# A change to a kernel

A Trainium2 kernel in raw Bass. Each change is traced through the code before it is run; then its result is given, and at the end why.

## The inputs

From the reference program:

~~~python
D_MODEL = 1024
BATCH = 1
SEQ = 512
DEPTH = 2
CHUNK = 64
HGRN_BLOCK = 16
SB_BLOCK = 128
N_EVEN = (DEPTH + 1) // 2
N_ODD = DEPTH // 2
A_HEADS = 4
A_DK = 128
A_DV = 128
A_QK = A_HEADS * A_DK
A_V = A_HEADS * A_DV
B_HEADS = 4
B_HD = 128
B_WIDTH = B_HEADS * B_HD
P_EVEN = 2 * A_QK + 2 * A_V + 3 * B_WIDTH
MIX_EVEN = A_V + B_WIDTH
C_HEADS = 8
C_DQK = 64
C_DV = 128
C_QK = C_HEADS * C_DQK
C_V = C_HEADS * C_DV
C_CONV = 4
P_ODD = 2 * C_QK + 2 * C_V + 2 * C_HEADS
FFN_DIM = 2816
FFN_CONV = 3
EPS = 1e-6
DEPTH_2 = 1
HEAD_DIM = 64
N_HEADS = D_MODEL // HEAD_DIM
N_HEADS_A = N_HEADS // 2
N_HEADS_B = N_HEADS - N_HEADS_A
DILATED_CONFIGS = ((128, 1), (512, 4), (2048, 16))
BLOCK = 128
KV_RANK = D_MODEL // 8
IDX_HEADS = 8
IDX_DIM = 64
IDX_SCALE = (IDX_HEADS * IDX_DIM) ** -0.5
TOPK_MAX = 256
D_FF = -(-8 * D_MODEL // (3 * 256)) * 256
D_IN = sum(SPLITS)
_drawn_inputs = setup_inputs
def setup_inputs(seed=0):
    out = dict(first_inputs(seed))
    for name, value in second_inputs(seed + 1).items():
        if name != "x":
            out[name + "_2"] = value
    return out
def setup_inputs(seed=0):
    import zlib
    import numpy as np
    out = dict(_drawn_inputs(seed))
    spreads = {}
    factors = {'norm_mix_g': 4.187,
     'norm_ffn_g': 4.337,
     'hgrn_norm_g': 7.382,
     'odd_conv_b': 7.48,
     'odd_norm_g': 8.0,
     'ffn_conv_b': 5.152,
     'b_ada_2': 3.361,
     'g_attn_2': 3.771,
     'kv_norm_g_2': 8.0,
     'g_ffn_2': 8.0,
     'g_final_2': 2.791}
    for name, (base, spread) in spreads.items():
        noise = np.random.default_rng([zlib.crc32(name.encode()), seed]).standard_normal(out[name].shape)
        drawn = base * np.exp(spread * noise) if base else spread * noise
        out[name] = jnp.asarray(drawn.astype(out[name].dtype))
    for name, factor in factors.items():
        out[name] = (out[name] * factor).astype(out[name].dtype)
    return out
~~~

## The kernel

This version passes the check below. Parts that the changes do not touch are left out, as marked.

~~~python
from contextlib import ExitStack
import numpy as np
import concourse.bass as bass
from concourse import mybir
F32 = mybir.dt.float32
F32R = mybir.dt.float32r
U8 = mybir.dt.uint8
ALU = mybir.AluOpType
ACT = mybir.ActivationFunctionType
ds = bass.ds
P = 128
D = 1024
T = 512
KT = D // P
NTB = T // P
FF = 2816
FT = FF // P
EPS = 1e-6
CHUNK = 1024
RAW = 2
SPL = 4
TRI = sum(T - P * i for i in range(NTB))
NEG = -1e30
TAKEN = -3e38
TOPK = min(256, T // 4)
N_HEADS = 16
COLS = [("c", 8), ("c2", 8), ("ada_b", 144), ("norm_mix_g", 16), ("norm_ffn_g", 16), ("hgrn_g", 4),
        ("oconv_w", 32), ("oconv_b", 8), ("onorm_g", 8), ("fconv_w", 132), ("fconv_b", 44),
        ("final_g", 8), ("g_attn", 8), ("kv_g", 1), ("g_ffn", 8), ("g_final", 8), ("eps", 1), ("gate_b", 2)]
COL = {}
NCOL = 0
# ... lines 32 to 34 left out
PHASES = [("even_in", 28, (7, 7, 7, 7)), ("even_out", 8, (2, 2, 2, 2)), ("ffn0", 44, (11, 11, 11, 11)),
          ("down0", 24, (2, 2, 2, 2)), ("odd_in", 24, (6, 6, 6, 6)), ("odd_out", 8, (2, 2, 2, 2)),
          ("ffn1", 44, (11, 11, 11, 11)), ("down1", 24, (2, 2, 2, 2)), ("idx_in", 6, (2, 2, 1, 1)),
          ("attn_in", 16, (4, 4, 4, 4)), ("attn_out", 8, (2, 2, 2, 2)), ("ffn2", 44, (11, 11, 11, 11)),
          ("down2", 24, (2, 2, 2, 2))]
N0, G0 = {}, {}
NCHUNK = 0
_g = (1, 1, 1, 1)
for _name, _n, _u in PHASES:
    N0[_name], G0[_name] = NCHUNK, _g
    NCHUNK += _n
    _g = tuple(a + b for a, b in zip(_g, _u))
ADA_FIRST = 4
ADA_GROUPS = 36
ADA_DIRECT = 1
ADA_BODIES = ADA_GROUPS - ADA_FIRST
DOWN = (8, 8, 6)
OFF_I = [0, 512, 1024, 896]
OFF_J = [896, 1024, 512, 0]
BANK_I = [(0, 0), (1, 0), (2, 0), (1, 384)]
BANK_J = [(1, 384), (2, 0), (1, 0), (0, 0)]
def slopes():
    s = 2.0 ** (-8.0 * (np.arange(N_HEADS, dtype=np.float32) + 1.0) / N_HEADS)
    return [float(v) for v in s[0::2]], [float(v) for v in s[1::2]]
SLOPE_A, SLOPE_B = slopes()
QLI = [0, 1, 2, 3, 4, 6, 7, 8]
IDX_SCALE = 512.0 ** -0.5
GW = 40
CONST = [("ident", 128), ("ones", 128), ("neg_incl", 128), ("neg_ones", 128), ("after", 128),
         ("neg", 128), ("zero", 128), ("dist", 512), ("logmult", 512), ("sel", 1024), ("selcol", 64)]
CST = {}
NCONST = 0
# ... lines 67 to 69 left out
NMASK = 11
# ... lines 71 to 97 left out
class Link:
    def __init__(self, eng, sem):
        self.eng, self.sem, self.n = eng, sem, 0
    def __call__(self, ins):
        ins.then_inc(self.sem, 1)
        self.n = self.n + 1
        self.eng.wait_ge(self.sem, self.n)
    def inside(self, i, per):
        self.base = self.n
        self.n = self.base + i * per
    def left(self, count, per):
        self.n = self.base + count * per
def build(nc, x_in, wstream, adastream, cols_in, const_in, mask_in, gatew_in, wiw_in, wuk_in, wuv_in, out):
    with ExitStack() as ctx:
        def sem(name):
            return ctx.enter_context(nc.semaphore(name))
        def sb(name, shape, dt=F32, where=ctx):
            return where.enter_context(nc.sbuf_tensor(name, shape, dt))
        X = sb("x_res", [P, KT, T])
        raw = sb("w_raw", [P, RAW, CHUNK])
        whi = [sb(f"w_hi{s}", [P, CHUNK], F32R) for s in range(SPL)]
        wlo = [sb(f"w_lo{s}", [P, CHUNK], F32R) for s in range(SPL)]
        ada_raw = sb("ada_raw", [P, 2, CHUNK])
        ada_acc = sb("ada_acc", [P, 512])
# ... lines 122 to 135 left out
        G = [ctx.enter_context(nc.psum_tensor(f"gemm{i}", [P, T], F32)) for i in range(4)]
        M = [ctx.enter_context(nc.psum_tensor(f"mix{i}", [P, T], F32)) for i in range(4)]
# ... lines 138 to 140 left out
        def const(name, n=128, rows=P):
            return cst[0:rows, CST[name]:CST[name] + n]
        def col(name, i=0, n=1):
            return cols[:, ds(COL[name] + i, n)]
# ... lines 145 to 152 left out
        with ExitStack() as r:
            E1 = sb("e_e1", [P, 2, TRI], F32, r)
            PP = sb("e_pp", [P, 2, TRI], F32, r)
            AO = sb("e_aoff", [P, 4, 768], F32, r)
            QP = sb("e_qp", [P, 4, T], F32, r)
            KP = sb("e_kp", [P, 4, T], F32, r)
            AD = sb("e_adiag", [P, 4, T], F32, r)
            KK = sb("e_k", [P, 4, T], F32, r)
            PT = sb("e_pt", [P, 20, T], F32, r)
            VT = sb("e_vt", [P, 2, NTB, T], F32, r)
            HG = work
        with ExitStack() as r:
            NUM = sb("o_num", [P, 8, T], F32, r)
            OE = sb("o_e", [P, 2, TRI], F32, r)
            OW = sb("o_w", [P, 2, TRI], F32, r)
            QK = sb("o_qk", [P, 8, T], F32, r)
            OG = sb("o_og", [P, 8, T], F32, r)
            OV = sb("o_v", [P, NTB, D], F32, r)
# ... lines 171 to 173 left out
            GI = sb("o_gi", [8, T], F32, r)
            GF = sb("o_gf", [8, T], F32, r)
            GA = sb("o_ga", [8, T], F32, r)
            GE = sb("o_ge", [8, T], F32, r)
            GB = sb("o_gb", [8, T], F32, r)
            GM = sb("o_gm", [8, T], F32, r)
            SEL = sb("o_sel", [8, 1024], F32, r)
            SELC = sb("o_selcol", [P, 64], F32, r)
            am = sb("o_am", [P, 32], F32, r)
        with ExitStack() as r:
            sb("b_over_h", [P, 2 * KT * T], F32, r)
            T2 = sb("b_t2", [P, 18, T], F32, r)
            VA = sb("b_va", [P, NTB, T], F32, r)
            CT = sb("b_ct", [P, NTB, P], F32, r)
            SC = sb("b_score", [P, TRI], F32, r)
            DL = sb("b_dist", [P, 1024], F32, r)
            BI = sb("b_bias", [P, 2, TRI], F32, r)
            Z = sb("b_z", [P, 2, TRI], F32, r)
            PS = sb("b_pt", [P, TRI], F32, r)
            OL = sb("b_ol", [P, T], F32, r)
# ... lines 194 to 216 left out
        w_hi_done = sem("w_hi_done")
        w_split = sem("w_split")
        pe_done = sem("pe_done")
        gfree = [sem(f"gemm_free{i}") for i in range(4)]
# ... lines 221 to 229 left out
        hhi_ready = sem("h_hi_tiles")
# ... lines 231 to 238 left out
        S = {}
        def sig(name):
            if name not in S:
                S[name] = sem(name)
            return S[name]
        block = ctx.enter_context(nc.Block())
        FILL = {"even_in": 0, "even_out": 1, "ffn0": 2, "odd_in": 3, "odd_out": 4, "ffn1": 5,
                "idx_in": 6, "attn_out": 7, "ffn2": 8}
        @block.sync
        def _(sp):
            sp.dma_start(cols[:], cols_in).then_inc(const_in_sem, 16)
            sp.dma_start(cst[:], const_in[:, 0:CST["dist"]]).then_inc(const_in_sem, 16)
            def ada(a, slot):
                sp.wait_ge(ada_used, a - 1 - 4 * ADA_DIRECT)
                sp.dma_start(ada_raw[:, slot, :], adastream[ds(a, 1)].rearrange("a p n -> p (a n)")).then_inc(ada_loaded[slot], 16)
            def weights(n, slot, wait):
                if wait:
                    sp.wait_ge(w_split, n - RAW + 1)
                sp.dma_start(raw[:, slot, :], wstream[ds(n, 1)].rearrange("a p n -> p (a n)")).then_inc(raw_loaded[slot], 16)
            sp.dma_start(X[:], x_in).then_inc(x_loaded, 16)
# ... lines 259 to 264 left out
            def ahead(begin, end, group):
                with sp.Fori(begin, end) as b:
                    for u in range(4):
                        weights(4 * b + RAW + u, u % RAW, True)
                        if group is not None:
                            ada(4 * b + 4 * (group - begin) + u, u % 2)
# ... lines 271 to 284 left out
        def _(pool):
            def split_at(n, it, u, wait):
                s = u % SPL
                pool.wait_ge(raw_loaded[u % RAW], 16 * (4 // RAW) * it + 16 * (u // RAW) + 16)
                if wait:
                    pool.wait_ge(pe_done, n - SPL + 1)
                    pool.tensor_tensor(pgate[:], pgate[:], pgate[:], ALU.mult)
                pool.tensor_scalar(whi[s][:], raw[:, u % RAW, :], 1.0, 0.0, ALU.mult, ALU.add).then_inc(w_hi_done, 1)
                pool.wait_ge(w_hi_done, n + 1)
                pool.tensor_tensor(wlo[s][:], raw[:, u % RAW, :], whi[s][:].bitcast(F32), ALU.subtract).then_inc(w_split, 1)
            pool.memset(pgate[:], 0.0).then_inc(sig("pool_gate"), 1)
            pool.wait_ge(sig("pool_gate"), 1)
            for u in range(4):
                split_at(u, 0, u, u >= SPL)
            with pool.Fori(1, NCHUNK // 4) as b:
                for u in range(4):
# ... lines 301 to 304 left out
        def _(pe):
            def three(out_ap, w_h, w_l, r_h, r_l, first, last):
                pe.matmul(out_ap, w_h, r_h, start=first, stop=False)
                pe.matmul(out_ap, w_h, r_l, start=False, stop=False)
                return pe.matmul(out_ap, w_l, r_h, start=False, stop=last)
            def mod_direct(q, bank):
                pe.wait_ge(ada_first[q], 64)
                for n in range(4):
                    for k in range(KT):
                        w = ada_early[:, 4 * q + k // 2, (k % 2) * 512 + n * P:(k % 2) * 512 + (n + 1) * P]
                        mm = pe.matmul(bank[:, n:n + 1], w, cact[:, k:k + 1], start=(k == 0), stop=(k == KT - 1))
                mm.then_inc(mod_whole, 1)
            def mod_sum(q, slot=0, early=None):
                if early is None:
                    pe.wait_ge(ada_used, 4 * q + 4 - 4 * ADA_DIRECT)
                    pe.wait_ge(mod_added, q + 1)
                else:
                    pe.wait_ge(ada_used, 4 * early + 4)
                    pe.wait_ge(mod_added, early + 1)
                for n in range(4):
                    acc = sqt[:, 0, n * P:(n + 1) * P] if slot else ada_acc[:, n * P:(n + 1) * P]
                    mm = pe.matmul(modps[:, n:n + 1], acc, const("ones")[:, 0:1], start=True, stop=True)
                mm.then_inc(mod_mm, 1)
            def tile_chunk(n, s, bank, uses):
                pe.wait_ge(w_split, n + 1)
                pe.wait_ge(gfree[bank], uses)
                for k in range(KT):
                    mm = three(G[bank][:], whi[s][:, k * P:(k + 1) * P], wlo[s][:, k * P:(k + 1) * P],
                               Hhi[:, k, :], Hlo[:, k, :], k == 0, k == KT - 1)
                mm.then_inc(pe_done, 1)
            def token_body(n, s0, uses, between=None):
                for u in range(4):
                    if u and between is not None:
                        between(u)
                    s = (s0 + u) % SPL
                    pe.wait_ge(w_split, n + u + 1)
                    for j in range(NTB):
                        if u == 0:
                            pe.wait_ge(gfree[j], uses[j])
                        for kk in range(2):
                            k = 2 * u + kk
                            a, b = Hhi[:, k, j * P:(j + 1) * P], Hlo[:, k, j * P:(j + 1) * P]
                            wh, wl = whi[s][:, kk * T:(kk + 1) * T], wlo[s][:, kk * T:(kk + 1) * T]
                            pe.matmul(G[j][:], a, wh, start=(k == 0), stop=False)
                            pe.matmul(G[j][:], a, wl, start=False, stop=False)
                            mm = pe.matmul(G[j][:], b, wh, start=False, stop=(k == KT - 1))
                    mm.then_inc(pe_done, 1)
            def first_pair(phase, fill):
                pe.wait_ge(w_split, N0[phase] + 2)
                for u in range(2):
                    pe.wait_ge(gfree[u], G0[phase][u])
                for k in range(KT):
                    pe.wait_ge(h_ready, KT * fill + k + 1)
                    for u in range(2):
                        s = (N0[phase] + u) % SPL
                        mm = three(G[u][:], whi[s][:, k * P:(k + 1) * P], wlo[s][:, k * P:(k + 1) * P],
                                   Hhi[:, k, :], Hlo[:, k, :], k == 0, k == KT - 1)
                        if k == KT - 1:
                            mm.then_inc(pe_done, 1)
            def tiles(phase, bodies, done=0, ada=None, ada_bodies=None):
                if done == 0 and phase in FILL:
                    first_pair(phase, FILL[phase])
                    for u in (2, 3):
                        tile_chunk(N0[phase] + u, (N0[phase] + u) % SPL, u, G0[phase][u])
                    if ada is not None:
                        mod_sum(ada)
                    first = 1
                else:
                    first = 0
                split = bodies if ada_bodies is None else ada_bodies
                for begin, end, group in ((first, split, ada), (max(first, split), bodies, None)):
                    if end > begin:
                        with pe.Fori(begin, end) as i:
                            for u in range(4):
                                tile_chunk(4 * i + N0[phase] + 4 * done + u, (N0[phase] + u) % SPL, u, i + G0[phase][u] + done)
                            if group is not None:
                                mod_sum(i + group)
            def down(phase, p_fill, ada=None):
                with pe.Fori(0, 2) as i:
                    c = 0
                    for m in range(4):
                        k = 0
                        pe.wait_ge(gfree[m], i + G0[phase][m])
                        for nk in DOWN:
                            pe.wait_ge(w_split, 12 * i + N0[phase] + c + 1)
                            for kk in range(nk):
                                if m == 0:
                                    pe.wait_ge(p_ready, FT * p_fill + k + 1)
                                s = (N0[phase] + c) % SPL
                                mm = three(G[m][:], whi[s][:, kk * P:(kk + 1) * P], wlo[s][:, kk * P:(kk + 1) * P],
                                           Phi[:, k, :], Plo[:, k, :], k == 0, k == FT - 1)
                                k += 1
                            mm.then_inc(pe_done, 1)
                            c += 1
                            if ada is not None and c % 4 == 0:
                                mod_sum(3 * i + ada + c // 4 - 1)
            def norm_scale(r):
                pe.wait_ge(sq_added, KT * (r + 1))
                for j in range(NTB):
                    mm = pe.matmul(normps[:, j:j + 1], sqacc[:, j * P:(j + 1) * P], const("ones")[:, 0:1], start=True, stop=True)
                if r == 4:
                    pe.wait_ge(gsq_added, KT + 1)
                    for j in range(NTB):
                        mm = pe.matmul(normps[:, 4 + j:5 + j], work[:, 2, j * P:(j + 1) * P], const("ones")[:, 0:1], start=True, stop=True)
                mm.then_inc(norm_sum, 1)
            def bcast(ps, count):
                pe.wait_ge(diag_ready, count)
                for j in range(NTB):
                    mm = pe.matmul(ps[:, j * P:(j + 1) * P], const("ones"), diag[:, j * P:(j + 1) * P], start=True, stop=True)
                mm.then_inc(rstd_bc, 1)
            bc = [0]
            def norm(r):
                norm_scale(r)
                bc[0] += 1
                bcast(rstdps, bc[0])
# ... lines 420 to 425 left out
            def stick_z(h):
                bk = G if h % 2 == 0 else M
                if h == 0:
                    for u in range(4):
                        pe.wait_ge(gfree[u], G0["even_out"][u])
                if h == 1:
                    pe.wait_ge(sig("hgrn_y"), 4)
# ... lines 433 to 438 left out
            def stick_r(h):
                bk = G if h % 2 == 0 else M
                pe.wait_ge(sig("stick_p"), h + 1)
                for i in range(NTB):
                    w = T - P * i
                    mm = pe.matmul(bk[i][:, 0:w], const("neg_incl"), PP[:, h % 2, OFF_I[i]:OFF_I[i] + w],
                                   start=False, stop=True, skip_group_check=True)
                    for j in range(i + 1, NTB):
                        wj = T - P * j
                        mm = pe.matmul(bk[i][:, w - wj:w], const("neg_ones"), PP[:, h % 2, OFF_I[j]:OFF_I[j] + wj],
                                       start=False, stop=True, skip_group_check=True)
                mm.then_inc(sig("stick_r"), 1)
            def stick_o(h):
                bk = G if h % 2 == 0 else M
                pe.wait_ge(sig("stick_a"), h + 1)
                for i in range(NTB):
                    w = T - P * i
                    mm = pe.matmul(bk[0][:, i * P:T], VT[:, 1, i, h * P:(h + 1) * P], E1[:, h % 2, OFF_I[i]:OFF_I[i] + w],
                                   start=(i == 0), stop=(i == NTB - 1))
                mm.then_inc(sig("stick_o"), 1)
# ... lines 459 to 479 left out
            for c in range(12, 20):
                tile_chunk(N0["even_in"] + c, c % SPL, c % 4, G0["even_in"][c % 4] + c // 4)
                if c % 2 == 1:
                    level((c - 13) // 2)
            for i in range(2):
                token_body(N0["even_in"] + 20 + 4 * i, N0["even_in"] + 20, [g + 5 + i for g in G0["even_in"]],
                           between=lambda u: level(4 + 2 * i) if u == 2 else None)
                level(5 + 2 * i)
# ... lines 488 to 535 left out
            with pe.Fori(0, 2) as i:
                token_body(4 * i + N0["odd_in"] + 16, N0["odd_in"] + 16, [i + g + 4 for g in G0["odd_in"]])
                mod_sum(i + ADA_FIRST + 27)
            pe.wait_ge(sig("gate_scans"), 1)
# ... lines 540 to 542 left out
            def mmaxima(h):
                if h >= 2:
                    pe.wait_ge(sig("mexpo"), h - 1)
                pe.matmul(M[1 + 2 * (h % 2)][:], SEL[:, h * P:(h + 1) * P], GM[:], start=True, stop=True).then_inc(sig("mbc"), 1)
            def mscores(h):
                rows = slice(64 * (h % 2), 64 * (h % 2) + 64)
                if h == 0:
                    for u in range(4):
                        pe.wait_ge(gfree[u], G0["odd_out"][u])
                    pe.wait_ge(sig("qk_silu"), 8)
                else:
# ... lines 554 to 558 left out
                mm.then_inc(sig("ms"), 1)
            def head_row(h):
                return SELC[:, 8 * h:8 * h + 8]
            def mvalues(h):
                pe.wait_ge(sig("mw"), h + 1)
                if h >= 1:
                    pe.wait_ge(sig("mnum"), h)
                w = OW[:, h % 2, :]
                for i in range(NTB):
                    mm = pe.matmul(G[3][:, i * P:T], OV[:, i, h * P:(h + 1) * P], w[:, OFF_I[i]:OFF_I[i] + T - P * i],
                                   start=(i == 0), stop=(i == NTB - 1))
                mm.then_inc(sig("mo"), 1)
                pe.wait_ge(sig("mwsum"), h + 1)
                pe.matmul(M[0][0:8, :], head_row(h), work[:, 2 + h % 2, :], start=(h == 0), stop=True,
                          skip_group_check=True).then_inc(sig("mden"), 1)
            def msquares(h):
                pe.wait_ge(sig("msq"), h + 1)
                pe.matmul(M[2][0:8, :], head_row(h), sqt[:, h % 2, :], start=(h == 0), stop=True, skip_group_check=True).then_inc(sig("mss"), 1)
            pe.wait_ge(mod_added, ADA_FIRST + 30)
            pe.wait_ge(sig("gate_neg"), 1)
            mmaxima(0)
            mmaxima(1)
            mscores(0)
            pe.wait_ge(sig("gate_am"), 1)
            for h in range(8):
                if h + 2 < 8:
                    mmaxima(h + 2)
                if h + 1 < 8:
                    mscores(h + 1)
                mvalues(h)
                if h >= 1:
                    msquares(h - 1)
            msquares(7)
            pe.wait_ge(sig("minv"), 1)
            for h in range(8):
                if h >= 2:
                    pe.wait_ge(sig("my"), h - 1)
                pe.matmul(M[1 + 2 * (h % 2)][:], SEL[:, h * P:(h + 1) * P], GI[:], start=True, stop=True).then_inc(sig("minv_bc"), 1)
            tiles("odd_out", 2, ada=ADA_FIRST + 29)
            norm(3)
            tiles("ffn1", 11, ada=ADA_FIRST + 31, ada_bodies=1)
            down("down1", 1)
            norm_scale(4)
            bc[0] += 1
            bcast(rstdps, bc[0])
            first_pair("idx_in", FILL["idx_in"])
            bc[0] += 1
            bcast(M[1], bc[0])
            for c in range(2, 6):
                tile_chunk(N0["idx_in"] + c, (N0["idx_in"] + c) % SPL, c % 4, G0["idx_in"][c % 4] + c // 4)
            pe.wait_ge(sig("wi_split"), 1)
            for k in range(KT):
                w = slice(8 * k, 8 * k + 8)
                mm = three(M[0][0:8, :], wi_hi[:, w], wi_lo[:, w], Hhi[:, k, :], Hlo[:, k, :], k == 0, k == KT - 1)
            mm.then_inc(sig("wi_mm"), 1)
            def index_logits(h):
                rows = slice(64 * (h % 2), 64 * (h % 2) + 64)
                bk = M if h % 2 else G
                if h == 0:
                    for u in range(4):
                        pe.wait_ge(gfree[u], G0["attn_in"][u])
                if h == 1:
                    pe.wait_ge(sig("wi_ready"), 1)
                    pe.wait_ge(sig("x_normed"), KT)
                if h >= 2:
                    pe.wait_ge(sig("ix_relu"), h - 1)
                for j in range(NTB):
                    b, o = BANK_J[j]
                    mm = pe.matmul(bk[b][:, o:o + P * (j + 1)], T2[rows, h // 2, j * P:(j + 1) * P], T2[rows, 4, 0:P * (j + 1)],
                                   start=True, stop=True)
                mm.then_inc(sig("ix_mm"), 1)
            index_logits(0)
            pe.wait_ge(sig("wi_rows"), 1)
            for j in range(NTB):
                mm = pe.transpose(M[3][:, 8 * j:8 * j + 8], wirow[:, j * P:(j + 1) * P], const("ident")[0:8, 0:8])
            mm.then_inc(sig("wi_t"), 1)
            for h in range(1, 8):
                index_logits(h)
            pe.wait_ge(sig("ckv_sq"), 1)
            pe.wait_ge(sig("ix_relu"), 8)
            for j in range(NTB):
                mm = pe.matmul(normps[:, j:j + 1], sqt[:, 0, j * P:(j + 1) * P], const("ones")[:, 0:1], start=True, stop=True)
            mm.then_inc(norm_sum, 1)
            tiles("attn_in", 1)
            bc[0] += 1
            bcast(rstdps, bc[0])
            tiles("attn_in", 2, done=1)
            token_body(N0["attn_in"] + 12, N0["attn_in"] + 12, [g + 3 for g in G0["attn_in"]])
            pe.wait_ge(sig("ckv_n"), 1)
            for j in range(NTB):
                mm = pe.transpose(M[1][:, j * P:(j + 1) * P], T2[:, 5, j * P:(j + 1) * P], const("ident"))
            mm.then_inc(sig("ckv_t"), 1)
            for h in range(8):
                rows = slice(64 * (h % 2), 64 * (h % 2) + 64)
                if h == 0:
                    pe.wait_ge(gfree[0], G0["attn_out"][0])
                    pe.wait_ge(gfree[1], G0["attn_out"][1])
                    pe.wait_ge(gfree[2], G0["attn_out"][2])
                    pe.wait_ge(gfree[3], G0["attn_out"][3])
                if h >= 4:
                    pe.wait_ge(sig("ql_copied"), h - 3)
# ... lines 660 to 678 left out
            def turn(g):
                pe.wait_ge(sig("att_p"), g + 1)
                if g >= 1:
                    pe.wait_ge(sig("att_c"), g)
                for i in range(NTB):
                    b, o = BANK_I[i]
                    for j in range(i, NTB):
                        mm = pe.transpose(G[b][:, o + P * (j - i):o + P * (j - i) + P],
                                          Z[:, g % 2, OFF_J[j] + i * P:OFF_J[j] + (i + 1) * P], const("ident"))
                mm.then_inc(sig("att_t"), 1)
# ... lines 689 to 705 left out
            def unlatent(h):
                pe.wait_ge(sig("att_l"), h + 1)
                rows = slice(64 * (h % 2), 64 * (h % 2) + 64)
                if h % 2 == 0:
                    pe.wait_ge(h_ready, 56 + 4 + h // 2)
                pe.matmul(G[3][rows, :], wuv[:, h, :], OL[:], start=True, stop=True).then_inc(sig("att_u"), 1)
# ... lines 712 to 720 left out
            unlatent(7)
            tiles("attn_out", 2)
            norm(5)
            tiles("ffn2", 11)
# ... lines 725 to 727 left out
        def _(dve):
# ... lines 729 to 750 left out
            ADA_LINKS = 4
            def mod_add(q):
                dve.wait_ge(mod_mm, q + 1 - ADA_DIRECT)
                dve.tensor_tensor(modv[:, ds(4 * q, 4)], modps, cols[:, ds(4 * q + COL["ada_b"], 4)], ALU.add).then_inc(mod_added, 1)
            def residual(n, m, bank, gate):
                dve.wait_ge(pe_done, n + 1)
                dve.scalar_tensor_tensor(out=X[:, ds(m, 1), :].rearrange("p a t -> p (a t)"), in0=G[bank][:], scalar=modv[:, ds(gate + m, 1)],
                                         in1=X[:, ds(m, 1), :].rearrange("p a t -> p (a t)"), op0=ALU.mult, op1=ALU.add).then_inc(gfree[bank], 1)
            def add_square(r, m, slot, first):
                dve.wait_ge(sq_ready, m + KT * r + 1)
                if first:
                    ins = dve.tensor_copy(sqacc[:], sqt[:, slot, :])
                else:
                    dve.wait_ge(sq_added, m + KT * r)
                    ins = dve.tensor_tensor(sqacc[:], sqacc[:], sqt[:, slot, :], ALU.add)
                ins.then_inc(sq_added, 1)
            def inverse_rms(n, src):
                dve.wait_ge(rms_ready, src)
                link(dve.reciprocal(rst[:, 0:n], rms[:, 0:n]))
            def spread(c0):
                for j in range(NTB):
                    ins = dve.tensor_scalar(diag[:, j * P:(j + 1) * P], const("ident"), rst[:, c0 + j:c0 + j + 1], None, ALU.mult)
                ins.then_inc(diag_ready, 1)
                diags[0] += 1
            rms_n = [0]
            def norm(r, fill, g, shift_scale, between=None, first_gain=None):
                rms_n[0] += 1
                a = acol[:, 8 * r:8 * r + 8]
                def gain():
                    dve.wait_ge(mod_added, shift_scale[1] // 4 + 3)
                    link(dve.scalar_tensor_tensor(out=a, in0=modv[:, shift_scale[1]:shift_scale[1] + 8], scalar=1.0, in1=g,
                                                  op0=ALU.add, op1=ALU.mult))
# ... lines 783 to 800 left out
                def scaled(k):
                    dve.scalar_tensor_tensor(out=work[:, k % 4, :], in0=X[:, k, :], scalar=a[:, k:k + 1], in1=rstdps[:],
                                             op0=ALU.mult, op1=ALU.mult).then_inc(t_ready, 1)
                def low(k):
                    dve.wait_ge(hhi_ready, KT * fill + k + 1)
                    b = shift_scale[0] + k
                    dve.scalar_tensor_tensor(out=Hlo[:, k, :], in0=work[:, k % 4, :], scalar=modv[:, b:b + 1],
                                             in1=Hhi[:, k, :].bitcast(F32), op0=ALU.add, op1=ALU.subtract).then_inc(h_ready, 1)
# ... lines 809 to 823 left out
            def first_modulation():
                for q in range(ADA_DIRECT, ADA_FIRST):
                    for u in range(4):
                        ada_chunk(q, u, 0, early=True)
                    if q > ADA_DIRECT:
                        mod_add(q - 1)
                dve.wait_ge(mod_whole, 1)
                dve.tensor_tensor(modv[:, 0:4], M[0][:, 0:4], cols[:, COL["ada_b"]:COL["ada_b"] + 4], ALU.add).then_inc(mod_added, 1)
                mod_add(ADA_FIRST - 1)
# ... lines 833 to 852 left out
                    ins = dve.tensor_tensor(PP[:, h % 2, o], PP[:, h % 2, o], const("after"), ALU.mult)
                ins.then_inc(sig("stick_p"), 1)
            def stick_mask(h):
                dve.wait_ge(sig("stick_exp"), h + 1)
                for i in range(NTB):
                    ins = dve.copy_predicated(E1[:, h % 2, OFF_I[i]:OFF_I[i] + P], masks[:, 9, :], const("zero"))
                ins.then_inc(sig("stick_a"), 1)
            dve.wait_ge(sig("gates_ready"), 1)
            GD = PT[:, 12:16, :]
            QA = PT[:, 8:12, :]
# ... lines 863 to 867 left out
            def halves(ap, B):
                return ap.rearrange("p h t -> p (h t)").rearrange("p (n two b) -> p n two b", two=2, b=B)
            def update(B):
                g, hh = halves(GD, B), halves(HG[:], B)
                n = 2048 // (2 * B)
                tot_odd = g[:, :, 1, B - 1:B].broadcast_to([P, n, B])
                tot_even = g[:, :, 0, B - 1:B].broadcast_to([P, n, B])
                link(dve.tensor_tensor(hh[:, :, 0, :], hh[:, :, 0, :], tot_odd, ALU.mult))
                link(dve.tensor_tensor(g[:, :, 1, :], g[:, :, 1, :], tot_even, ALU.mult))
            def copies(L):
                bk = M
                m = 7 if L == 0 else L - 1
                for h in range(4):
                    dve.wait_ge(sig("lvl_mm"), 4 * L + h + 1)
                    if L:
                        dve.wait_ge(sig("lvl_copied"), 4 * L + h)
                    dve.copy_predicated(AD[:, h, :].rearrange("p (a t) -> p a t", a=4),
                                        masks[:, m:m + 1, :].broadcast_to([P, 4, P]),
                                        bk[h][:].rearrange("p (a t) -> p a t", a=4)).then_inc(sig("lvl_copied"), 1)
            for L in range(1, 10):
                B = 2 ** (L - 1)
# ... lines 889 to 928 left out
            def split_out(h):
                dve.wait_ge(hhi_ready, KT * 4 + h + 1)
                dve.tensor_tensor(Hlo[:, h, :], work[:, h % 2, :], Hhi[:, h, :].bitcast(F32), ALU.subtract).then_inc(h_ready, 1)
            def normed_x(r, g, bank=rstdps, done=False):
                if not done:
                    rms_n[0] += 1
                    inverse_rms(4, rms_n[0])
                spread(0)
                dve.wait_ge(rstd_bc, diags[0])
                for k in range(KT):
                    dve.scalar_tensor_tensor(out=X[:, k, :], in0=X[:, k, :], scalar=g[:, k:k + 1], in1=bank[:],
                                             op0=ALU.mult, op1=ALU.mult).then_inc(sig("x_normed"), 1)
            def residual_tiles(phase, r, gate, ada, c0):
                with dve.Fori(0, 2) as i:
                    if ada is not None:
                        link.inside(i, ADA_LINKS)
                    for u in range(4):
                        if ada is not None:
                            ada_chunk(i + ada, u, c0)
                        residual(4 * i + N0[phase] + u, 4 * i + u, u, gate)
                        add_square_prev(r, i, u)
                    if ada is not None:
# ... lines 951 to 953 left out
            def add_square_prev(r, i, u):
                dve.wait_ge(sq_ready, 4 * i + KT * r + u + 1)
                dve.wait_ge(sq_added, 4 * i + KT * r + u)
                dve.tensor_tensor(sqacc[:], sqacc[:], sqt[:, u % 2, :], ALU.add).then_inc(sq_added, 1)
            def clear_squares():
                link(dve.memset(sqacc[:], 0.0))
            clear_squares()
            residual_tiles("even_out", 1, 16, ADA_FIRST + 4, 0)
            norm(1, 2, col("norm_ffn_g", 0, 8), (24, 32))
            def ffn(phase, f, ada, c0, conv, ada_bodies=11):
                def bodies(begin, end, ada):
                    with dve.Fori(begin, end) as i:
                        if ada is not None:
                            link.inside(i - begin if begin else i, ADA_LINKS)
                        for jj in range(2):
# ... lines 969 to 979 left out
                            dve.wait_ge(z_ready, 2 * i + FT * f + jj + 1)
                            dve.wait_ge(pe_done, 4 * i + N0[phase] + 2 * jj + 2)
                            dve.tensor_tensor(work[:, 2 + jj, :], y, G[2 * jj + 1][:], ALU.mult).then_inc(gfree[2 * jj + 1], 1)
                            dve.wait_ge(phi_ready, 2 * i + FT * f + jj + 1)
# ... lines 984 to 992 left out
                else:
                    bodies(0, ada_bodies, ada)
                    bodies(ada_bodies, 11, None)
            def down(phase, r, gate, ada, gain=False):
                clear_squares()
                if gain:
                    dve.memset(work[:, 2, :], 0.0).then_inc(gsq_added, 1)
                with dve.Fori(0, 2) as i:
                    if ada is not None:
                        link.inside(i, 3 * ADA_LINKS)
                    for m in range(4):
                        if ada is not None and m < 3:
                            for u in range(4):
                                ada_chunk(3 * i + ada + m, u, 8 * i)
                            mod_add(3 * i + ada + m)
                        residual(12 * i + N0[phase] + 3 * m + 2, 4 * i + m, m, gate)
                        add_square_prev(r, i, m)
                        if gain:
# ... lines 1011 to 1059 left out
            def mexponents(h):
                dve.wait_ge(sig("mbc"), h + 1)
                for i in range(NTB):
                    n = T - P * i
                    ins = dve.tensor_scalar(OE[:, h % 2, OFF_I[i]:OFF_I[i] + n], M[1 + 2 * (h % 2)][:, i * P:T], am[:, 8 * i + h:8 * i + h + 1], 0.0,
                                            ALU.add, ALU.min)
                ins.then_inc(sig("mexpo"), 1)
# ... lines 1067 to 1081 left out
            def mweight_sum(h):
                dve.wait_ge(sig("mw"), h + 1)
                w, total = OW[:, h % 2, :], work[:, 2 + h % 2, :]
                dve.tensor_copy(total[:, 0:P], w[:, OFF_I[0]:OFF_I[0] + P])
                link(dve.tensor_tensor(total[:, P:T], w[:, OFF_I[0] + P:OFF_I[0] + T], w[:, OFF_I[1]:OFF_I[1] + T - P], ALU.add))
                link(dve.tensor_tensor(total[:, 2 * P:T], total[:, 2 * P:T], w[:, OFF_I[2]:OFF_I[2] + T - 2 * P], ALU.add))
                dve.tensor_tensor(total[:, 3 * P:T], total[:, 3 * P:T], w[:, OFF_I[3]:OFF_I[3] + P], ALU.add).then_inc(sig("mwsum"), 1)
# ... lines 1089 to 1124 left out
            def seg(j, n=None):
                return slice(OFF_J[j], OFF_J[j] + (P * (j + 1) if n is None else n))
# ... lines 1127 to 1164 left out
            def bias(g):
                if g < 8:
                    dve.scalar_tensor_tensor(out=BI[:, g % 2, 0:T], in0=DL[:, 0:T], scalar=-SLOPE_A[g], in1=DL[:, T:2 * T],
                                             op0=ALU.mult, op1=ALU.add).then_inc(sig("att_b"), 1)
                else:
                    for j in range(NTB):
                        ins = dve.scalar_tensor_tensor(out=BI[:, g % 2, seg(j)], in0=DL[:, 384 - P * j:T], scalar=-SLOPE_B[g - 8],
                                                       in1=SC[:, seg(j)], op0=ALU.mult, op1=ALU.add)
                    ins.then_inc(sig("att_b"), 1)
# ... lines 1174 to 1186 left out
            def normalise(g):
                dve.wait_ge(sig("att_e"), g + 1)
                q = slice(4 * (g % 2), 4 * (g % 2) + 4)
                link(dve.reciprocal(rsm[:, q], sm[:, q]))
                for j in range(NTB):
                    ins = dve.tensor_scalar(Z[:, g % 2, seg(j)], Z[:, g % 2, seg(j)], rsm[:, 4 * (g % 2) + j:4 * (g % 2) + j + 1], None, ALU.mult)
                ins.then_inc(sig("att_p"), 1)
            def pair_low(k):
                dve.wait_ge(hhi_ready, KT * 7 + k + 1)
                dve.tensor_tensor(Hlo[:, k, :], G[3][:], Hhi[:, k, :].bitcast(F32), ALU.subtract).then_inc(h_ready, 1)
# ... lines 1197 to 1215 left out
            clear_squares()
            residual_tiles("attn_out", 5, 112, None, 0)
            norm(6, 8, col("g_ffn", 0, 8), (120, 128))
            ffn("ffn2", 2, None, 0, None)
# ... lines 1220 to 1222 left out
        def _(act):
# ... lines 1224 to 1226 left out
            def square(m, slot):
                act.activation(sqt[:, slot, :], X[:, ds(m, 1), :].rearrange("p a t -> p (a t)"), ACT.Square).then_inc(sq_ready, 1)
            def norm(r, fill, shift):
                nrm[0] += 1
                act.wait_ge(norm_sum, nrm[0])
                act.activation(rms[:, 0:4], normps[:, 0:4], ACT.Sqrt, bias=col("eps"), scale=1.0 / D).then_inc(rms_ready, 1)
                high_tiles(shift)
            def high_tiles(shift):
                for k in range(KT):
                    act.wait_ge(t_ready, scaled[0] + k + 1)
                    act.activation(Hhi[:, k, :], work[:, k % 4, :], ACT.Identity, bias=modv[:, shift + k:shift + k + 1]).then_inc(hhi_ready, 1)
                scaled[0] += KT
# ... lines 1239 to 1246 left out
            def empty(c, tile, scale=1.0):
                act.wait_ge(pe_done, N0["even_in"] + c + 1)
                act.activation(PT[:, tile, :], G[c % 4][:], ACT.Copy, scale=scale).then_inc(gfree[c % 4], 1)
            for c in range(8):
                empty(c, 8 + c)
            for u in range(4):
                act.wait_ge(gfree[u], G0["even_in"][u] + 2)
            act.activation(KK[:], PT[:, 12:16, :], ACT.Sigmoid, scale=-1.0)
            act.activation(PT[:, 12:16, :], PT[:, 12:16, :], ACT.Sigmoid).then_inc(sig("gates_ready"), 1)
# ... lines 1256 to 1262 left out
            for u in range(4):
                act.wait_ge(gfree[u], G0["even_in"][u] + 3)
            link(act.activation(PT[:, 16:20, :], PT[:, 16:20, :], ACT.Silu))
            with act.Fori(0, 2) as i:
                act.wait_ge(pe_done, 4 * i + N0["even_in"] + 24)
                for j in range(4):
                    act.activation(VT[:, ds(i, 1), j, :].rearrange("p a t -> p (a t)"), G[j][:], ACT.Copy).then_inc(gfree[j], 1)
            def stick_soft(h):
                bk = G if h % 2 == 0 else M
                act.wait_ge(sig("stick_z"), h + 1)
                if h >= 2:
                    act.wait_ge(sig("stick_o"), h - 1)
                for i in range(NTB):
                    w = T - P * i
                    ins = act.activation(E1[:, h % 2, OFF_I[i]:OFF_I[i] + w], bk[i][:, 0:w], ACT.Abs)
                link(ins)
                link(act.activation(E1[:, h % 2, :], E1[:, h % 2, :], ACT.Exp, scale=-1.0))
                act.activation(E1[:, h % 2, :], E1[:, h % 2, :], ACT.Ln, bias=1.0).then_inc(sig("stick_l"), 1)
            def stick_weights(h):
                bk = G if h % 2 == 0 else M
                act.wait_ge(sig("stick_r"), h + 1)
                for i in range(NTB):
                    w = T - P * i
                    ins = act.activation(E1[:, h % 2, OFF_I[i]:OFF_I[i] + w], bk[i][:, 0:w], ACT.Exp)
                ins.then_inc(sig("stick_exp"), 1)
                act.wait_ge(sig("stick_o"), h + 1)
                act.activation(PT[:, h, :], bk[0][:], ACT.Copy).then_inc(sig("stick_evict"), 1)
            def between_blocks(L):
                for h in range(4):
                    act.wait_ge(sig("lvl_mm"), 4 * L + h + 1)
                    if L == 8 and h == 0:
                        act.wait_ge(sig("lvl_copied"), 32)
                    n, o = (256, 0) if L == 8 else (512, 256)
                    act.activation(AO[:, h, o:o + n], M[h][:, 0:n], ACT.Copy).then_inc(sig("lvl_copied"), 1)
# ... lines 1297 to 1314 left out
            for k in range(KT):
# ... lines 1316 to 1320 left out
                act.activation(Hhi[:, k, :], src, ACT.Copy).then_inc(hhi_ready, 1)
            def squares(r, phase, gain=None):
                with act.Fori(0, 2) as i:
                    for u in range(4):
                        act.wait_ge(gfree[u], i + G0[phase][u] + 1)
                        act.wait_ge(sq_added, 4 * i + KT * r + u - 1)
                        square(4 * i + u, u % 2)
                        if gain is not None:
                            act.wait_ge(gsq_added, 4 * i + u + 1)
                            act.activation(work[:, u % 2, :], X[:, ds(4 * i + u, 1), :].rearrange("p a t -> p (a t)"), ACT.Square,
                                           scale=cols[:, ds(4 * i + gain + u, 1)]).then_inc(gsq_ready, 1)
            squares(1, "even_out")
            norm(1, 2, 24)
            def ffn(phase, f, taps, bias):
                with act.Fori(0, 11) as i:
                    for jj in range(2):
                        y = work[:, jj, :]
                        j = 2 * i + jj
                        act.wait_ge(pe_done, 4 * i + N0[phase] + 2 * jj + 1)
                        act.wait_ge(gfree[2 * jj + 1], i + G0[phase][2 * jj + 1])
                        if taps is not None:
                            act.activation(y, G[2 * jj][:], ACT.Identity, bias=cols[:, ds(j + bias, 1)],
                                           scale=cols[:, ds(j + taps + 2 * FT, 1)]).then_inc(y_ready, 1)
                            act.wait_ge(gfree[2 * jj], i + G0[phase][2 * jj] + 1)
                            act.activation(y, y, ACT.Gelu_apprx_tanh).then_inc(z_ready, 1)
                        else:
                            act.activation(y, G[2 * jj][:], ACT.Silu).then_inc(z_ready, 1)
                            act.wait_ge(z_ready, j + FT * f + 1)
                            act.activation(rms[:, 30 + jj:31 + jj], y[:, 0:1], ACT.Copy).then_inc(gfree[2 * jj], 1)
                        act.wait_ge(gfree[2 * jj + 1], i + G0[phase][2 * jj + 1] + 1)
                        act.activation(Phi[:, ds(j, 1), :].rearrange("p a t -> p (a t)"), work[:, 2 + jj, :], ACT.Copy).then_inc(phi_ready, 1)
            ffn("ffn0", 0, COL["fconv_w"], COL["fconv_b"])
            squares(2, "down0")
            act.wait_ge(pe_done, N0["odd_in"])
            act.dma_start(gw_f[:], gatew_in).then_inc(small_loaded, 16)
            act.dma_start(SEL[:], const_in[0:8, CST["sel"]:CST["sel"] + 1024]).then_inc(small_loaded, 16)
            act.dma_start(SELC[:], const_in[:, CST["selcol"]:CST["selcol"] + 64]).then_inc(small_loaded, 16)
            norm(2, 3, 48)
            with act.Fori(0, 2) as i:
                for u in range(4):
                    c = 4 * i + u
                    y = QK[:, ds(c, 1), :].rearrange("p a t -> p (a t)")
                    act.wait_ge(pe_done, c + N0["odd_in"] + 1)
                    act.activation(y, G[u][:], ACT.Identity, bias=cols[:, ds(c + COL["oconv_b"], 1)],
                                   scale=cols[:, ds(c + COL["oconv_w"] + 24, 1)]).then_inc(sig("oy"), 1)
            for u in range(4):
                act.wait_ge(gfree[u], G0["odd_in"][u] + 2)
            for c in range(8):
                act.activation(QK[:, c, :], QK[:, c, :], ACT.Silu).then_inc(sig("qk_silu"), 1)
# ... lines 1370 to 1378 left out
            with act.Fori(0, 2) as i:
                for u in range(4):
                    c = 4 * i + u
                    act.wait_ge(pe_done, c + N0["odd_in"] + 9)
                    act.activation(OG[:, ds(c, 1), :].rearrange("p a t -> p (a t)"), G[u][:], ACT.Sigmoid).then_inc(gfree[u], 1)
            with act.Fori(0, 2) as i:
                act.wait_ge(pe_done, 4 * i + N0["odd_in"] + 20)
                for j in range(4):
                    act.activation(OV[:, j, ds(512 * i, 512)], G[j][:], ACT.Copy).then_inc(gfree[j], 1)
            def decays(h):
                act.wait_ge(sig("mexpo"), h + 1)
                act.activation(OE[:, h % 2, :], OE[:, h % 2, :], ACT.Exp).then_inc(sig("mexp"), 1)
            def numerators(h):
                act.wait_ge(sig("mo"), h + 1)
                if h >= 2:
                    act.wait_ge(sig("mss"), h - 1)
                act.activation(sqt[:, h % 2, :], G[3][:], ACT.Square).then_inc(sig("msq"), 1)
                act.activation(NUM[:, h, :], G[3][:], ACT.Copy).then_inc(sig("mnum"), 1)
# ... lines 1397 to 1412 left out
            squares(4, "down1", COL["final_g"])
            act.wait_ge(pe_done, N0["idx_in"])
            act.dma_start(wi_f[:], wiw_in).then_inc(small_loaded, 16)
            act.dma_start(DL[:], const_in[:, CST["dist"]:CST["dist"] + 1024]).then_inc(small_loaded, 16)
            act.dma_start(wuk[:], wuk_in).then_inc(small_loaded, 16)
            act.dma_start(wuv[:], wuv_in).then_inc(small_loaded, 16)
            def root():
                nrm[0] += 1
                act.wait_ge(norm_sum, nrm[0])
                act.activation(rms[:, 0:4], normps[:, 0:4], ACT.Sqrt, bias=col("eps"), scale=1.0 / D).then_inc(rms_ready, 1)
# ... lines 1423 to 1426 left out
            for c in range(6):
                act.wait_ge(pe_done, N0["idx_in"] + c + 1)
                if c == 5:
                    link(act.activation(sqt[:, 0, :], G[1][:], ACT.Square))
# ... lines 1431 to 1447 left out
            with act.Fori(0, 3) as i:
                for u in range(4):
                    act.wait_ge(pe_done, 4 * i + N0["attn_in"] + u + 1)
                    act.activation(T2[:, ds(4 * i + 6 + u, 1), :].rearrange("p a t -> p (a t)"), G[u][:], ACT.Copy).then_inc(gfree[u], 1)
            act.wait_ge(pe_done, N0["attn_in"] + 16)
            for j in range(4):
                act.activation(VA[:, j, :], G[j][:], ACT.Copy).then_inc(gfree[j], 1)
            for u in range(4):
                act.wait_ge(gfree[u], G0["attn_out"][u])
            act.activation(T2[:, 10:14, :], T2[:, 10:14, :], ACT.Copy, scale=0.125).then_inc(sig("qa_scaled"), 1)
            act.wait_ge(sig("ckv_t"), 1)
# ... lines 1459 to 1462 left out
            def exps(g):
                act.wait_ge(sig("att_m"), g + 1)
                for j in range(NTB):
                    o = slice(OFF_J[j], OFF_J[j] + P * (j + 1))
                    q = 4 * (g % 2) + j
                    ins = act.activation(Z[:, g % 2, o], Z[:, g % 2, o], ACT.Exp, bias=nmx[:, q:q + 1], accum_out=sm[:, q:q + 1])
                ins.then_inc(sig("att_e"), 1)
            def copy_turned(g):
                act.wait_ge(sig("att_t"), g + 1)
                if g >= 1:
                    act.wait_ge(sig("att_o"), g)
                act.activation(PS[:, 0:512], G[0][:], ACT.Copy)
                act.activation(PS[:, 512:1024], G[1][:], ACT.Copy)
                act.activation(PS[:, 1024:TRI], G[2][:, 0:256], ACT.Copy).then_inc(sig("att_c"), 1)
            def latent_out(h):
                act.wait_ge(sig("att_o"), 8 + h + 1)
                if h >= 1:
                    act.wait_ge(sig("att_u"), h)
                act.activation(OL[:], M[3][:], ACT.Copy).then_inc(sig("att_l"), 1)
            def pair_high(k):
                if k < 4:
                    act.wait_ge(sig("att_o"), 2 * k + 2)
                else:
                    act.wait_ge(sig("att_u"), 2 * (k - 4) + 2)
                act.activation(Hhi[:, k, :], G[3][:], ACT.Copy).then_inc(hhi_ready, 1)
# ... lines 1488 to 1507 left out
def tile_chunks(w):
    m = w.shape[1] // 128
    return w.reshape(8, 128, m, 128).transpose(2, 1, 0, 3).reshape(m, 128, 1024)
def token_chunks(w):
    g = w.shape[1] // 512
    return w.reshape(4, 2, 128, g, 512).transpose(3, 0, 2, 1, 4).reshape(4 * g, 128, 1024)
def down_chunks(w):
    t = w.reshape(FT, 128, 8, 128).transpose(2, 1, 0, 3)
    out = np.zeros((8, 3, 128, 8, 128), w.dtype)
    out[:, 0], out[:, 1], out[:, 2, :, :6] = t[:, :, 0:8], t[:, :, 8:16], t[:, :, 16:22]
    return out.reshape(24, 128, 1024)
def pair_tiles(w):
    return w.reshape(D, 2, FT, 128).transpose(0, 2, 1, 3).reshape(D, 2 * FF)
# ... lines 1521 to 1535 left out
    def ada(a):
        return a.reshape(4, 2, 128, 12, 512).transpose(3, 0, 2, 1, 4).reshape(48, 128, 1024)
    adastream = np.concatenate([ada(i["ada_w"][0]), ada(i["ada_w"][1]), ada(i["w_ada_2"][0])], 0)
    cols = np.zeros((128, NCOL), np.float32)
    def put(name, v):
        v = np.asarray(v, np.float32).reshape(-1, 128).T
        cols[:, COL[name]:COL[name] + v.shape[1]] = v
# ... lines 1543 to 1552 left out
    def small(w_):
        n = w_.shape[1]
        return np.ascontiguousarray(w_.reshape(8, 128, n).transpose(1, 0, 2).reshape(128, 8 * n))
# ... lines 1556 to 1564 left out
def kernel(**inputs):
    import concourse.bacc as bacc
    from concourse.bass_utils import run_bass_kernel_spmd
    nc = bacc.Bacc("TRN2", target_bir_lowering=False, num_devices=1)
    arrays = prepare({name: np.asarray(value) for name, value in inputs.items()})
    args = {name: nc.dram_tensor(name, a.shape, mybir.dt.from_np(a.dtype), kind="ExternalInput").ap() for name, a in arrays.items()}
    out = nc.dram_tensor("out", (P, KT, T), F32, kind="ExternalOutput").ap()
    build(nc, out=out, **args)
    result = run_bass_kernel_spmd(nc, [arrays], core_ids=[0]).results[0]["out"]
    return np.ascontiguousarray(result.transpose(1, 0, 2).reshape(D, T).T.reshape(1, T, D))
~~~

## The check

Each version is built for the chip and then run in the instruction-level simulator with its race detector on. The run must end, and the outputs must be finite and agree with the reference within bounds. A version can fail by a data race, a semaphore race, a deadlock, NaN or inf, wrong values, a read of memory that it has not written, or a refusal by the build. The simulator fills memory that was never written with NaN and refuses most reads of bytes that still belong to an earlier tile. The race detector takes semaphore waits and drains, with what follows from them, as order. Queue order serves between TensorE's matmuls and transposes, except in the row-tile case below; on another engine it does not order a compute instruction's write after an earlier compute instruction's read, whatever the distance. It also counts as data races, when nothing orders them, two engines on one PSUM bank and 32-partition quadrant, reads included; two matmuls from different row tiles of one tiling mode into one bank and quadrant; and two Pool instructions in which different Q7 cores both read or both write the same 16 partitions, the cores being counted from each operand's start partition. A wait on an engine's compute instruction covers its earlier compute instructions. Most reads of SBUF or PSUM bytes last written under another tensor's name are refused, padding included.

## Change 1, to the kernel above

~~~diff
--- before.py
+++ after.py
@@ -349,13 +349,14 @@
                             pe.matmul(G[j][:], a, wl, start=False, stop=False)
                             mm = pe.matmul(G[j][:], b, wh, start=False, stop=(k == KT - 1))
                     mm.then_inc(pe_done, 1)
-            def first_pair(phase, fill):
-                pe.wait_ge(w_split, N0[phase] + 2)
-                for u in range(2):
+            def first_tiles(phase, fill, count):
+                for u in range(count):
                     pe.wait_ge(gfree[u], G0[phase][u])
                 for k in range(KT):
                     pe.wait_ge(h_ready, KT * fill + k + 1)
-                    for u in range(2):
+                    for u in range(count):
+                        if k == 0:
+                            pe.wait_ge(w_split, N0[phase] + u + 1)
                         s = (N0[phase] + u) % SPL
                         mm = three(G[u][:], whi[s][:, k * P:(k + 1) * P], wlo[s][:, k * P:(k + 1) * P],
                                    Hhi[:, k, :], Hlo[:, k, :], k == 0, k == KT - 1)
@@ -363,9 +364,7 @@
                             mm.then_inc(pe_done, 1)
             def tiles(phase, bodies, done=0, ada=None, ada_bodies=None):
                 if done == 0 and phase in FILL:
-                    first_pair(phase, FILL[phase])
-                    for u in (2, 3):
-                        tile_chunk(N0[phase] + u, (N0[phase] + u) % SPL, u, G0[phase][u])
+                    first_tiles(phase, FILL[phase], 4)
                     if ada is not None:
                         mod_sum(ada)
                     first = 1
@@ -601,7 +600,7 @@
             norm_scale(4)
             bc[0] += 1
             bcast(rstdps, bc[0])
-            first_pair("idx_in", FILL["idx_in"])
+            first_tiles("idx_in", FILL["idx_in"], 2)
             bc[0] += 1
             bcast(M[1], bc[0])
             for c in range(2, 6):
~~~

### Trace

1. The hunks, in order.
   - `first_pair(phase, fill)` becomes `first_tiles(phase, fill, count)`. It touches banks G[0..count-1], `gfree`, `w_split`, `h_ready`, `pe_done` and the whi/wlo slots. The wait `w_split >= N0 + 2` is replaced by one wait per chunk at k == 0.
   - `tiles` drops the two `tile_chunk` calls for u = 2, 3 and calls `first_tiles(..., 4)`. G[2] and G[3] are now written inside the k loop.
   - `idx_in` calls `first_tiles("idx_in", ..., 2)`, so its banks are as before.

2. Do four open chunks fit the weight slots? SPL = 4 and Pool's `split_at` waits `pe_done >= n - SPL + 1` for chunk n. For N0 + 3 that is `pe_done >= N0`, met by the chunks before the phase. Chunk N0 + 4 needs `pe_done >= N0 + 1`, which comes at k = 7, u = 0, after that slot's last matmul. On the raw side, chunk N0 + 3 waits `w_split >= N0 + 2`, which Pool meets without PE's chunks of this phase. In ffn0, N0 = 36: slots 0, 1, 2, 3 are filled once `pe_done` is 36. No cycle arises here.

3. Are the slots read only after the split? At k = 0, u = 0 waits `w_split >= N0 + 1`, and u = 3 waits N0 + 4. Later k read the same slots. Since `w_split` follows the write of wlo, which itself waits for `w_hi_done`, both halves are complete. For `idx_in`, count = 2 gives N0 + 1 and N0 + 2, equal in coverage to the removed wait. `tile_chunk` starts at c = 2 with its own waits.

4. Does the `pe_done` order still suit its consumers? At k = 7 the increments come for u = 0, 1, 2, 3 in that order, N0 + 1 to N0 + 4. A consumer of bank u waits N0 + u + 1, and that bank's last matmul carries exactly that increment. Each accumulation group has its own bank, so a `start=True` in G[2] cannot clear the bits of G[0]. The Trainium skill puts the cleared region at one bank times the quadrants written.

5. Can waiting early for `gfree[2]` and `gfree[3]` hang? The count is `G0[phase][u]`, all releases of the phases before. For ffn0 the last of those are even_out's residuals, and for odd_in down0's. Their norm follows the last residual, so `h_ready` already lies behind them. The waits depend on nothing from the new chunks. No hang comes from them.

6. What did the removed placement give besides `gfree`? The old `tile_chunk` for u = 2, 3 was issued after `first_pair` had waited `h_ready >= KT*fill + 8`. Now G[2] and G[3] are first written after `KT*fill + 1` only. Which phases use those banks as scratch beforehand, without touching `gfree`? The candidates are even_out, odd_out and attn_out.

7. even_out: `stick_weights` on ACT reads G for even heads; the last is h = 2. The Hhi copies in `for k in range(KT)` are issued later on ACT, with source lines partly left out. The first `h_ready` of this fill should follow a `hhi_ready` from ACT, and a wait on ACT covers its earlier reads. `stick_z` and DVE's part are partly unseen; no fault shows in the printed lines.

8. odd_out: G[3] holds `mvalues(7)`, read by ACT in `numerators(7)`: Square, then the NUM copy with `mnum`. The `msq` wait covers the Square only. Is the copy covered? `h_ready >= 33` comes from `split_out(0)`, which waits `hhi_ready >= 33`. That ACT copy should stand after the numerators on ACT's queue; its lines are left out. It consumes normalised `work` data, behind `minv`. G[0..2] feed `mweights`, whose `mw` PE waits for in `mvalues`. Nothing fails in what is printed.

9. attn_out: fill is 7, so the k = 0 wait is `h_ready >= 57`. `unlatent(h)` writes `G[3][rows, :]` for heads 0 to 7, rows 0-63 for even h and 64-127 for odd. `pair_high(k)` for k >= 4 waits `att_u >= 2*(k-4)+2` and reads `G[3][:]`. `pair_low(k)` waits `hhi_ready >= 56 + k + 1` and reads `G[3][:]` again before raising `h_ready`. For k = 7: `att_u >= 8`, `hhi_ready >= 64`, then `h_ready` reaches 64.

10. The PE trace at the end of attention. `unlatent(6)` waits `h_ready >= 56 + 4 + 3 = 63`, so pair 6 has been read. It writes rows 0-63 of G[3]. `unlatent(7)` waits `att_l >= 8`, writes rows 64-127 and raises `att_u` to 8. The next line is `tiles("attn_out", 2)`, hence `first_tiles("attn_out", 7, 4)`.
   - `gfree[0..3] >= G0["attn_out"]`: already met, since PE waited for all four at h == 0 of the latent queries.
   - k = 0: `h_ready >= 57`, already met at 63.
   - u = 0, 1, 2: `w_split`, three matmuls each into G[0], G[1], G[2].
   - u = 3: `w_split >= N0 + 4`, then a matmul with `start=True` over all of G[3].
   
   Is there any wait for pair 7's reads before that? `att_u = 8` is raised by PE itself, and the readers run after it. `w_split` comes from Pool, whose waits here are on loads, its own signals and `pe_done`, none raised by pair 7. The wait for 64 stands at k = 7, after 21 matmuls into G[3] (seven k, three each). Nothing orders `pair_high(7)` on ACT or `pair_low(7)` on DVE against PE's write of G[3].

11. Does the old form close this? G[3] was first written by `tile_chunk(N0 + 3, ...)`, behind `h_ready >= 64`, which `pair_low(7)` raises after its read and after `pair_high(7)` via `hhi_ready`. Moving the chunk removed precisely that cover. G[0] and G[1] are read by `copy_turned`, and so is G[2]. Those are ACT reads before `latent_out(7)`, whose `att_l` PE waited for, so they stay covered.

12. The remaining phases: ffn0, odd_in, ffn1 and ffn2 have norm input from X, with `gfree` guarding each G bank. even_in finds the banks unused. No further conflict is seen.

13. Weighing: the finding in step 10 is missing order, independent of exact timing. PE writes bank G[3], all quadrants, while ACT and then DVE may read it. If the timing falls badly, tile 7 of the attention output would also be wrong, but the unordered accesses are reported regardless. No earlier deadlock or refusal was found. The forecast is a data race on G[3] at the start of attn_out.

Verdict before the run: it fails with a data race (chance of passing: 4 in 100).

### Result

The version failed with a data race.

~~~text
PsumBankConflict: PSUM bank conflict (core 0): Activation READ(gemm3) and the earlier PE WRITE(gemm3) both use PSUM bank 3, partitions 0-31, and nothing orders them: the earlier instruction is PE instruction #6340 and engine Activation is only synchronized with PE instructions through #6328.
Prior Instruction I-4928 :  PE Matmult out=[dt.float32@gemm3_set:[[512, 128], [1, 512]]] in=[dt.float32r@h_hi_set:[[4096, 128], [1, 512]], dt.float32r@w_lo1_set:[[1024, 128], [1, 128]]] start_tensor_calc=False stop_tensor_calc=False tile_size=(128, 128) tile_position=(0, 0) 
Current Instruction I-10156 : ACT Activation wait:S[att_u]>=8 out=[dt.float32r@h_hi_set+3584:[[4096, 128], [1, 512]]] in=[dt.float32@gemm3_set:[[512, 128], [1, 512]], 0, 1, 0] func=ActivationFunctionType.Copy  update:S[h_hi_tiles]++1
~~~

## Trying a fix

Step 10 found this: `h_hi_set+3584` is k = 7, so the reader is `pair_high(7)`. Its `att_u>=8` reaches PE #6328. Twelve matmuls later, #6340 with `w_lo1` closes u = 3 at k = 0. Only attn_out must keep `G[3]` behind `h_ready >= 64`; three tiles can stay interleaved.

~~~diff
--- before.py
+++ after.py
@@ -363,7 +363,9 @@
                         if k == KT - 1:
                             mm.then_inc(pe_done, 1)
-            def tiles(phase, bodies, done=0, ada=None, ada_bodies=None):
+            def tiles(phase, bodies, done=0, ada=None, ada_bodies=None, together=4):
                 if done == 0 and phase in FILL:
-                    first_tiles(phase, FILL[phase], 4)
+                    first_tiles(phase, FILL[phase], together)
+                    for u in range(together, 4):
+                        tile_chunk(N0[phase] + u, (N0[phase] + u) % SPL, u, G0[phase][u])
                     if ada is not None:
                         mod_sum(ada)
@@ -719,5 +721,5 @@
                 values(g)
             unlatent(7)
-            tiles("attn_out", 2)
+            tiles("attn_out", 2, together=3)
             norm(5)
             tiles("ffn2", 11)
~~~

In attn_out the first write of `G[3]` now follows `h_ready >= 64`, raised by `pair_low(7)` after both reads. `G[2]` stays early, behind `att_c` like `G[0]` and `G[1]`. Chunk order and the `pe_done` count are unchanged, and the weight slot still fills without new waits. The other phases keep four tiles; the run reached attn_out without reporting them. Only ffn2 follows, with its banks guarded by `gfree`, so a hidden fault is unlikely. Chance of passing: 93 in 100.

The patched version passed the check.

The run confirms that holding back only the fourth tile of `attn_out` is enough in the check; it was not run on a chip. The patch cures the fault and gives up one tile's interleaving there. That `G[2]` lies behind the last `att_c`, 16, rests partly on left-out lines: the printed `turn` waits for 15 at most. `unlatent(7)` also waits for `att_l`, which covers that copy if ACT issues it before `latent_out(7)`; the calls are not printed either. The passing run bears the order out for the checker.

## Why change 1 failed

The deciding rule comes from the check: a PE write and an ACT read of one bank and quadrant need an order. Before the change, `h_ready >= 64` gave it. The Trainium skill (PSUM page) makes the simultaneous case a real collision with wrong reads. Here a `start=True` matmul can also overwrite head data before it is read, so a chip could give wrong values (not run).

The trace in hindsight. Step 10 decided it, and its count of 21 matmuls into G[3] before the wait for 64 holds. The message names the ACT read; the DVE read in `pair_low(7)` is equally unordered by the code, though unreported. Steps 7 and 8 leaned on left-out lines for `even_out` and `odd_out`. The patched version keeps four tiles in both phases, so that doubt is settled for the checker. The deadlock doubts in steps 2 and 5 are settled likewise.

To carry over. When a PE tile is moved ahead of per-tile input waits, check who last used its PSUM bank as scratch, and whether the waits that remain before its first write cover those reads. A free count such as `gfree` that the scratch use never raises does not protect them.
